# A change to a kernel

A Trainium2 kernel in raw Bass. Each change is traced through the code before it is run; then its result is given, and at the end why.

## The inputs

From the reference program:

~~~python
D_MODEL = 1024
BATCH = 1
SEQ = 2048
DEPTH = 1
N_MIXERS = 2
ATTN_HEADS = 16
ATTN_KV_HEADS = 2
ATTN_HEAD_DIM = 64
WINDOW = 128
BLOCK = 128
ATTN_QKV_WIDTH = (ATTN_HEADS + 2 * ATTN_KV_HEADS) * ATTN_HEAD_DIM
MLSTM_HEADS = 8
MLSTM_QK_DIM = 64
MLSTM_V_DIM = 128
CHUNK = 64
MLSTM_IN_WIDTH = MLSTM_HEADS * (2 * MLSTM_QK_DIM + 2 * MLSTM_V_DIM) + 2 * MLSTM_HEADS
D_FF = 2816
CONV_WIDTH = 3
PLE_DIM = 256
LN_EPS = 1e-5
ALPHA = (2.0 * DEPTH) ** 0.25
BETA = (8.0 * DEPTH) ** -0.25
kernel_name = "hybrid_swa_sink_mlstm_convffn_deepnorm"
N_ATTN_LAYERS = _n_layers_of(0)
N_MLSTM_LAYERS = _n_layers_of(1)
_drawn_inputs = setup_inputs
def setup_inputs(seed: int = 0) -> dict:
    key = jax.random.key(seed)
    ks = jax.random.split(key, 24)
    nrm = lambda k, shape: jax.random.normal(k, shape, jnp.float32)
    NA, NM = N_ATTN_LAYERS, N_MLSTM_LAYERS
    f_bias = jnp.broadcast_to(jnp.linspace(3.0, 6.0, MLSTM_HEADS, dtype=jnp.float32), (NM, MLSTM_HEADS))
    mlstm_b_gates = jnp.concatenate(
        [0.1 * nrm(ks[8], (NM, MLSTM_HEADS)), f_bias + 0.1 * nrm(ks[9], (NM, MLSTM_HEADS))], axis=-1)
    return {
        "x": nrm(ks[0], (BATCH, SEQ, D_MODEL)),
        "p": nrm(ks[1], (DEPTH, BATCH, SEQ, PLE_DIM)),
        "attn_w_qkv": nrm(ks[2], (NA, D_MODEL, ATTN_QKV_WIDTH)) * D_MODEL ** -0.5,
        "attn_b_qkv": 0.02 * nrm(ks[3], (NA, ATTN_QKV_WIDTH)),
        "attn_sinks": 0.5 * nrm(ks[4], (NA, ATTN_HEADS)),
        "attn_w_o": nrm(ks[5], (NA, ATTN_HEADS * ATTN_HEAD_DIM, D_MODEL)) * (ATTN_HEADS * ATTN_HEAD_DIM) ** -0.5 * BETA,
        "mlstm_w_in": nrm(ks[6], (NM, D_MODEL, MLSTM_IN_WIDTH)) * D_MODEL ** -0.5,
        "mlstm_b_gates": mlstm_b_gates,
        "mlstm_w_out": nrm(ks[7], (NM, MLSTM_HEADS * MLSTM_V_DIM, D_MODEL)) * (MLSTM_HEADS * MLSTM_V_DIM) ** -0.5 * BETA,
        "ln1_g": 1.0 + 0.02 * nrm(ks[10], (DEPTH, D_MODEL)),
        "ln1_b": 0.02 * nrm(ks[11], (DEPTH, D_MODEL)),
        "ffn_w_up": nrm(ks[12], (DEPTH, D_MODEL, 2 * D_FF)) * D_MODEL ** -0.5,
        "ffn_conv_w": nrm(ks[13], (DEPTH, CONV_WIDTH, 2 * D_FF)) * CONV_WIDTH ** -0.5,
        "ffn_conv_b": 0.02 * nrm(ks[14], (DEPTH, 2 * D_FF)),
        "ffn_w_down": nrm(ks[15], (DEPTH, D_FF, D_MODEL)) * D_FF ** -0.5 * BETA,
        "ple_w": nrm(ks[16], (DEPTH, PLE_DIM, D_MODEL)) * PLE_DIM ** -0.5,
        "ple_gate_w": nrm(ks[17], (DEPTH, D_MODEL, D_MODEL)) * D_MODEL ** -0.5,
        "ple_gate_b": 0.02 * nrm(ks[18], (DEPTH, D_MODEL)),
        "ln2_g": 1.0 + 0.02 * nrm(ks[19], (DEPTH, D_MODEL)),
        "ln2_b": 0.02 * nrm(ks[20], (DEPTH, D_MODEL)),
    }
def setup_inputs(seed=0):
    import zlib
    import numpy as np
    out = dict(_drawn_inputs(seed))
    spreads = {}
    factors = {'attn_b_qkv': 5.879,
     'attn_sinks': 5.822,
     'ln1_g': 2.987,
     'ln1_b': 2.894,
     'ffn_conv_b': 6.984,
     'ple_gate_b': 64.0,
     'ln2_g': 8.07,
     'ln2_b': 8.379}
    for name, (base, spread) in spreads.items():
        noise = np.random.default_rng([zlib.crc32(name.encode()), seed]).standard_normal(out[name].shape)
        drawn = base * np.exp(spread * noise) if base else spread * noise
        out[name] = __import__('jax').numpy.asarray(drawn.astype(out[name].dtype))
    for name, factor in factors.items():
        out[name] = (out[name] * factor).astype(out[name].dtype)
    return out
~~~

## The kernel

This version passes the check below. Parts that the changes do not touch are left out, as marked.

~~~python
from contextlib import ExitStack
import concourse.bass as bass
from concourse import mybir
F32 = mybir.dt.float32
F32R = mybir.dt.float32r
ALU = mybir.AluOpType
ACT = mybir.ActivationFunctionType
P = 128
SEQ, D = 2048, 1024
HEADS, KV, HD = 16, 2, 64
FF, PLE = 2816, 256
T = 1024
NCH = SEQ // T
TT = T // P
KT = D // P
HALF = 512
PAIRS = HEADS // KV
NF = FF // P
GROUPS = NF // 2
ALPHA = 2.0 ** 0.25
EPS = 1e-5
MASKED = -1e30
U_K, U_V, U_Q, U_O, U_P, U_G, U_F = 0, 1, 2, 10, 18, 20, 28
UNITS = U_F + 3 * NF
RAW_COUNT = (1 + 10 + (UNITS - 12) // 2, 1 + (UNITS - 12) // 2)
def build(nc, x, p, w_qkv, b_qkv, sinks, w_o, ln1_g, ln1_b, w_up, conv_w, conv_b, w_down,
          ple_w, gate_w, gate_b, ln2_g, ln2_b, out):
    x_v = x.rearrange("b (c t p) d -> (b c) p t d", t=TT, p=P)
    p_v = p.rearrange("l b (c t p) d -> (l b c) p t d", t=TT, p=P)
    out_v = out.rearrange("b (c t p) d -> (b c) t p d", t=TT, p=P)
    wqkv_v = w_qkv.rearrange("l (k p) n -> (l p) k n", p=P)
    wo_v = w_o.rearrange("l (two k p) n -> l two p k n", two=KV, p=HD)
    wup_v = w_up.rearrange("l (k p) n -> (l p) k n", p=P)
    wdn_v = w_down.rearrange("l (f p) n -> (l p) f n", p=P)
    wg_v = gate_w.rearrange("l (k p) n -> (l p) k n", p=P)
    wp_v = ple_w.rearrange("l (k p) n -> (l p) k n", p=P)
    with ExitStack() as ctx:
        base = 16512
        ctx.enter_context(nc.sbuf_tensor("arena", [P, (nc.sbuf_usable_end - base) // 4 - 16], F32))
        taken = [base]
        def at(name, shape, dt, offset):
            return nc.alloc_sbuf_tensor_at(name, shape, dt, offset=offset)
        def room(nbytes):
            o = taken[0]
            taken[0] += (nbytes + 31) // 32 * 32
            assert taken[0] <= nc.sbuf_usable_end
            return o
        def small(name, shape, dt=F32):
            n = 4
            for s in shape[1:]:
                n *= s
            return at(name, shape, dt, room(n))
        r1 = room(8 * KT * T)
        xT = [at(f"xT{i}", [P, KT, T], F32R, r1 + 4 * KT * T * i) for i in range(2)]
        r2 = room(8 * KT * T)
        oT = [at(f"oT{i}", [P, PAIRS, T], F32R, r2 + 4 * PAIRS * T * i) for i in range(2)]
# ... lines 57 to 65 left out
        g2_b = at("g2_b", [P, D], F32, r2 + 16384)
        b2_b = at("b2_b", [P, D], F32, r2 + 20480)
        gate_bb = at("gate_bb", [P, D], F32, r2 + 24576)
        half_tmp = at("half_tmp", [P, 2, HALF], F32, r2 + 28672)
# ... lines 70 to 114 left out
        mv = small("mv", [P, TT, 2])
        rstd = small("rstd", [P, TT, 1])
        mhalf = small("mhalf", [P, 1])
        ysum = small("ysum", [P, TT, 1])
        nmean = small("nmean", [P, TT, 1])
        ysq = small("ysq", [P, TT, 1])
        ps = [ctx.enter_context(nc.psum_tensor(f"ps{i}", [P, HALF], F32)) for i in range(8)]
        def sem(name):
            return ctx.enter_context(nc.semaphore(name))
        raw_in = [sem("raw_in0"), sem("raw_in1")]
        w_hi, w_lo, rows_done = sem("w_hi"), sem("w_lo"), sem("rows_done")
        waited = sem("waited")
        const_in, const_ok, turned, cols_ok = sem("const_in"), sem("const_ok"), sem("turned"), sem("cols_ok")
        x_in_ok = [sem("x_in_ok0"), sem("x_in_ok1"), sem("x_in_ok2")]
        x_turned, x_hi, x_lo = sem("x_turned"), sem("x_hi"), sem("x_lo")
        k_ps, k_sum, k_hi, k_lo = sem("k_ps"), sem("k_sum"), sem("k_hi"), sem("k_lo")
        v_ps, v_sum, v_turned, v_ok, masks_ok = sem("v_ps"), sem("v_sum"), sem("v_turned"), sem("v_ok"), sem("masks_ok")
        q_ps, q_sum, q_hi, q_lo = sem("q_ps"), sem("q_sum"), sem("q_hi"), sem("q_lo")
        qk_done, logits_ok, sink_arg, exp_done = sem("qk_done"), sem("logits_ok"), sem("sink_arg"), sem("exp_done")
        rden_ok, prob_ok, prob_turned = sem("rden_ok"), sem("prob_ok"), sem("prob_turned")
        probT_ok = [sem("probT_ok0"), sem("probT_ok1")]
        pv_done, o_hi, o_lo, kv_kept = sem("pv_done"), sem("o_hi"), sem("o_lo"), sem("kv_kept")
        y_in, wo_ps, wo_acc, z_ok = sem("y_in"), sem("wo_ps"), sem("wo_acc"), sem("z_ok")
        gate_in, prod_half, act_hi_half, act_half = (sem("gate_in"), sem("prod_half"), sem("act_hi_half"),
                                                     sem("act_half"))
        p_in_ok, p_turned, p_hi, p_lo = sem("p_in_ok"), sem("p_turned"), sem("p_hi"), sem("p_lo")
        ple_ps, ple_ok, ln1_in, ln2_in = sem("ple_ps"), sem("ple_ok"), sem("ln1_in"), sem("ln2_in")
        z_turned, x1_sum, x1_hi, x1_lo, x1_rows = (sem("z_turned"), sem("x1_sum"), sem("x1_hi"),
                                                   sem("x1_lo"), sem("x1_rows"))
        gate_ps, gate_sum, gate_sig, gate_acc = sem("gate_ps"), sem("gate_sum"), sem("gate_sig"), sem("gate_acc")
        ln1_var, ln1_rstd = sem("ln1_var"), sem("ln1_rstd")
        up_ps, h_ok, conv_g, conv_done, gelu_ok = (sem("up_ps"), sem("h_ok"), sem("conv_g"),
                                                   sem("conv_done"), sem("gelu_ok"))
        prod_ok, act_hi, act_lo = sem("prod_ok"), sem("act_hi"), sem("act_lo")
        down_ps, down_acc = sem("down_ps"), sem("down_acc")
        y_done, y_summed, ln2_mean, ln2_sq = sem("y_done"), sem("y_summed"), sem("ln2_mean"), sem("ln2_sq")
        ln2_scaled, ln2_rstd, ln2_ok, ln2_ok_last, stored = (sem("ln2_scaled"), sem("ln2_rstd"), sem("ln2_ok"),
                                                           sem("ln2_ok_last"), sem("stored"))
        CREDIT = {"w_lo": 1, "up_ps": 3, "q_sum": 2, "q_lo": 2, "qk_done": 5, "logits_ok": 1,
                  "pv_done": 2, "o_lo": 2, "act_lo": 1, "h_ok": 4, "conv_done": 1, "down_ps": 1,
                  "down_acc": 4, "stored": 1}
        CR = CREDIT
        def raw_of(u):
            return 0 if u == 0 or 2 <= u <= 11 else (1 if u == 1 else (u + 1) % 2)
        def raw_turn(u):
            if u < 2:
                return 0
            if u <= 11:
                return u - 1
            return 11 + (u - 13) // 2 if raw_of(u) == 0 else 1 + (u - 12) // 2
        def slot_of(u):
            if u < U_O:
                return u % 2
            if u < U_P:
                return (u - U_O) % 4
            if u < U_F:
                return (u - U_P) % 4
            return (0, 1, 0, 1)[u - U_F] if u < U_F + 4 else (0, 1, 2, 3, 0, 1)[(u - U_F - 4) % 6] if u < UNITS - 2 \
                else 2 + u % 2
        def split(slot):
            return wst[slot]
        def as_k(w):
            return w[:, :].rearrange("p (k m) -> p k m", k=KT)
        def as_2(w):
            return w[:, :].rearrange("p (k n) -> p k n", k=2)
        def wait_apart(eng, s, value):
            eng.wait_ge(s, value)
            eng.sem_inc(waited, 1)
        def f32(ap):
            return ap.bitcast(F32)
        block = ctx.enter_context(nc.Block())
        @block.sync
        def _(sp):
            def stationary(u, wv, col, w_lo_least):
                r = raw_of(u)
                wait_apart(sp, w_lo, w_lo_least)
                d = as_k(raw[r])
                sp.dma_start(d[:, 0:4, :], wv[:, 0:4, bass.ds(col, P)]).then_inc(raw_in[r], 16)
                sp.dma_start(d[:, 4:8, :], wv[:, 4:8, bass.ds(col, P)]).then_inc(raw_in[r], 16)
            def queries(j, w_lo_least):
                wait_apart(sp, w_lo, w_lo_least)
                d = as_k(raw[0])
                for h in range(2):
                    sp.dma_start(d[:, :, h * HD:(h + 1) * HD],
                                 wqkv_v[:, :, bass.ds((j + h * PAIRS) * HD, HD)]).then_inc(raw_in[0], 16)
            def moving_rows(u, wv, k, h, w_lo_least):
                r = raw_of(u)
                wait_apart(sp, w_lo, w_lo_least)
                for i in range(2):
                    sp.dma_start(raw[r][:, i * HALF:(i + 1) * HALF],
                                 wv[:, k + i, h * HALF:(h + 1) * HALF]).then_inc(raw_in[r], 16)
            def out_rows(i, w_lo_least):
                r = raw_of(U_O + i)
                h, k = i // 4, 2 * (i % 4)
                wait_apart(sp, w_lo, w_lo_least)
                for a in range(2):
                    sp.dma_start(as_2(raw[r])[a * HD:(a + 1) * HD, :, :],
                                 wo_v[0, a, :, k:k + 2, h * HALF:(h + 1) * HALF]).then_inc(raw_in[r], 16)
            def down_rows(u, f, w_lo_least):
                r = raw_of(u)
                wait_apart(sp, w_lo, w_lo_least)
                for i in range(2):
                    sp.dma_start(raw[r][:, i * HALF:(i + 1) * HALF],
                                 wdn_v[:, f, i * HALF:(i + 1) * HALF]).then_inc(raw_in[r], 16)
            with sp.Fori(0, NCH) as c:
# ... lines 220 to 257 left out
                sp.dma_start(g2_b[:, :], ln2_g[0, :].partition_broadcast(P)).then_inc(ln2_in, 16)
                sp.dma_start(b2_b[:, :], ln2_b[0, :].partition_broadcast(P)).then_inc(ln2_in, 16)
                with sp.Fori(1, GROUPS) as g:
                    n = n0 + U_F + 4 + (g - 1) * 6
# ... lines 262 to 271 left out
        def _(pe):
            pe.sem_inc(up_ps, CR["up_ps"])
            pe.sem_inc(qk_done, CR["qk_done"])
            pe.sem_inc(pv_done, CR["pv_done"])
            pe.sem_inc(down_ps, CR["down_ps"])
            def mm3(o, a, b, start, stop):
                pe.matmul(o, a[0], b[0], start=start, stop=False, skip_group_check=True)
                pe.matmul(o, a[0], b[1], start=False, stop=False, skip_group_check=True)
                return pe.matmul(o, a[1], b[0], start=False, stop=stop, skip_group_check=True)
            pe.wait_ge(const_ok, 3)
            pe.wait_ge(const_in, 16 * 8)
            for i, n in enumerate((88, 88, 26)):
                pe.transpose(ps[i][:, 0:n], rows[0:n, i, :], ident[0:n, 0:n]).then_inc(turned, 1)
            def x_turn(c, n):
                h, k = n // 8, n % 8
                if n in (0, 4, 8):
                    pe.wait_ge(x_in_ok[n // 4], (c + 1) * 16)
                if n >= 6:
                    pe.wait_ge(x_lo, c * 16 + n - 5)
                for i in range(4):
                    last = pe.transpose(ps[(4, 5, 6, 7, 0, 1)[n % 6]][:, i * P:(i + 1) * P],
                                        x_in[:, 4 * h + i, k * P:(k + 1) * P], ident[:, :])
                last.then_inc(x_turned, 1)
# ... lines 295 to 307 left out
            def project_v(c):
                w = split(slot_of(U_V))
                pe.wait_ge(w_lo, c * UNITS + U_V + 1 + CR["w_lo"])
                for h in range(2):
                    for k in range(KT):
                        last = mm3(ps[4 + h][:, :], [as_k(w[i])[:, k, :] for i in range(2)],
                                   [xT[i][:, k, h * HALF:(h + 1) * HALF] for i in range(2)], k == 0, k == KT - 1)
                    last.then_inc(v_ps, 1)
            def v_turn(c):
                for h in range(2):
                    pe.wait_ge(v_sum, c * 2 + h + 1)
                    for i in range(4):
                        last = pe.transpose(ps[6 + h][:, i * P:(i + 1) * P],
                                            v_tmp[:, (4 * h + i) * P:(4 * h + i + 1) * P], ident[:, :])
                    last.then_inc(v_turned, 1)
            def pair(c, j, par, q, qk, pv, other=None):
                J = c * PAIRS + j
                w = split((par + 1) % 2)
                for b in range(TT):
# ... lines 327 to 360 left out
                    if pv:
# ... lines 362 to 369 left out
                        last.then_inc(pv_done, 1)
            def rows_part(c, u, lhs, kk, k, tiles, first, last_k, done, before=None):
                w = split(slot_of(u))
                for t in tiles:
                    if before:
                        before(t)
                    last = mm3(ps[t][:, :], [lhs[i][:, k, t * P:(t + 1) * P] for i in range(2)],
                               [as_2(w[i])[:, kk, :] for i in range(2)], first, last_k)
                    if last_k:
                        last.then_inc(done, 1)
                return last
            def rows_unit(c, u, lhs, k0, a, first, last_k, done, before=None, between=None):
                pe.wait_ge(w_lo, c * UNITS + u + 1 + CR["w_lo"])
                for kk in range(2):
                    if between:
                        between(k0 + kk)
                    last = rows_part(c, u, lhs, kk, k0 + kk, range(4 * a, 4 * a + 4), first and kk == 0,
                                     last_k and kk == 1, done, before if kk == 0 else None)
                if a == 1 and not last_k:
                    last.then_inc(rows_done, 1)
            def up(c, f, F):
                for a in range(2):
                    w = split(a)
                    pe.wait_ge(w_lo, f["w"] + a)
                    for h in range(2):
                        pe.wait_ge(h_ok, F * 4 + a * 2 + h - 3 + CR["h_ok"])
                        for k in range(KT):
                            last = mm3(ps[2 * a + h][:, :], [as_k(w[i])[:, k, :] for i in range(2)],
                                       [xT[i][:, k, h * HALF:(h + 1) * HALF] for i in range(2)],
                                       k == 0, k == KT - 1)
                        last.then_inc(up_ps, 1)
            def down(c, g, wl, last_group=False):
# ... lines 402 to 405 left out
                G = (c * GROUPS + g) * 16
# ... lines 407 to 416 left out
            with pe.Fori(0, NCH) as c:
# ... lines 418 to 437 left out
                def first_units(b):
                    k = b // 2
                    rows_part(c, U_O + k // 2, oT, k % 2, k, (2 * (b % 2), 2 * (b % 2) + 1), k == 0, False, wo_ps)
                pair(c, 8, 0, False, False, True, first_units)
                for i in range(2):
                    rows_unit(c, U_O + i, oT, 2 * i, 1, i == 0, False, wo_ps,
                              lambda t: pe.wait_ge(o_lo, (c + 1) * 2 * PAIRS + CR["o_lo"] - (t < 7)) if i == 0 else None)
                pe.wait_ge(o_lo, (c + 1) * 2 * PAIRS + CR["o_lo"])
                for a in range(2):
                    for i in range(2, 4):
                        rows_unit(c, U_O + i, oT, 2 * i, a, False, i == 3, wo_ps)
                for a in range(2):
                    for i in range(4):
                        rows_unit(c, U_O + 4 + i, oT, 2 * i, a, i == 0, i == 3, wo_ps,
                                  (lambda t: pe.wait_ge(wo_acc, c * 16 + t + 1)) if i == 0 else None)
                    if a == 0:
                        pe.wait_ge(p_in_ok, (c + 1) * 16)
# ... lines 455 to 464 left out
                        def before(t):
                            if h == 0 and t >= 4:
                                pe.wait_ge(wo_acc, c * 16 + 8 + t + 1)
                            if h == 1:
                                pe.wait_ge(ple_ok, c * 16 + t + 1)
                        rows_unit(c, U_P + h, pT, 0, a, True, True, ple_ps, before)
                def x1_turn(n):
                    h, k = n // 8, n % 8
                    if n < 4:
                        pe.wait_ge(ple_ok, c * 16 + 12 + n + 1)
                    else:
                        pe.wait_ge(x1_sum, c * 16 + n - 3)
                    if k == 0:
                        pe.wait_ge(z_ok, c * 8 + 4 * h + 4)
                    for i in range(4):
                        last = pe.transpose(ps[4 + n % 4][:, i * P:(i + 1) * P],
                                            y[:, 4 * h + i, k * P:(k + 1) * P], ident[:, :])
                    last.then_inc(z_turned, 1)
                for n in range(4):
                    x1_turn(n)
                def turn_between(k):
                    if k > 0:
                        for n in ([3 + k] if k <= 4 else [2 * k - 2, 2 * k - 1]):
                            x1_turn(n)
                    pe.wait_ge(x1_lo, c * 16 + k + 1)
# ... lines 490 to 512 left out
                def group(g):
                    w = c * UNITS + (g - 1) * 6 + U_F + 4 + 1 + CR["w_lo"]
                    up(c, {"w": w}, c * NF + g * 2)
                    down(c, g - 1, w + 3)
                    up(c, {"w": w + 4}, c * NF + g * 2 + 1)
# ... lines 518 to 521 left out
        def _(sc):
# ... lines 523 to 534 left out
            sc.sem_inc(stored, CR["stored"])
            def high(c, u, turn, freed):
                r = raw_of(u)
                sc.wait_ge(raw_in[r], (turn + 1) * 32)
                if freed is not None:
                    sc.wait_ge(*freed)
                sc.activation(split(slot_of(u))[0][:, :], raw[r][:, :], ACT.Copy).then_inc(w_hi, 1)
            def high_of(c, u, freed):
                high(c, u, c * RAW_COUNT[raw_of(u)] + raw_turn(u), freed)
            def up_used(F, a):
                return up_ps, F * 4 + a * 2 + 2 + CR["up_ps"]
            def down_used(G):
                return down_ps, (G + 1) * 16 + CR["down_ps"]
            def rows_used(c, u):
                if U_P <= u < U_G:
                    return ple_ps, c * 16 + (u - U_P + 1) * 8
                i, s, a = (u - U_O, wo_ps, 0) if u < U_P else (u - U_G, gate_ps, 6)
                return (s, c * 16 + (i // 4 + 1) * 8) if i % 4 == 3 else (rows_done, c * 12 + a + i - i // 4 + 1)
            def copy(o, i):
                return sc.activation(o, i, ACT.Copy)
            def pair(c, j, par, q, qk, pv):
                J = c * PAIRS + j
# ... lines 557 to 577 left out
            def q_high(J, half):
                m = J * 2 + half
                sc.wait_ge(q_sum, m + 1 + CR["q_sum"])
                sc.wait_ge(qk_done, (J - 1) * 8 + half * 4 + 4 + CR["qk_done"])
                copy(qT[0][:, half * HALF:(half + 1) * HALF], q_tmp[:, half * HALF:(half + 1) * HALF]).then_inc(q_hi, 1)
            def out_high(J, j, g):
                sc.wait_ge(pv_done, J * 8 + 4 * g + 4 + CR["pv_done"])
                copy(oT[0][:, j, g * HALF:(g + 1) * HALF], ps[6 + g][:, :]).then_inc(o_hi, 1)
            def exps(J, b):
                sc.wait_ge(logits_ok, J * 8 + b + 1 + CR["logits_ok"])
                for h in range(2):
                    sc.activation(logit[:, b, h, :], logit[:, b, h, :], ACT.Exp, bias=negm[:, b, h:h + 1],
                                  scale=-1.0, accum_out=den[:, b, h:h + 1])
                if b % 2 == 1:
                    sc.wait_ge(sink_arg, J * 4 + b // 2 + 1)
                    sc.activation(esink[:, b - 1:b + 1, :], smx[:, b - 1:b + 1, :], ACT.Exp).then_inc(exp_done, 1)
            with sc.Fori(0, NCH) as c:
# ... lines 595 to 616 left out
                sc.wait_ge(kv_kept, c + 1)
                high_of(c, U_O + 2, None)
                high_of(c, U_O + 3, None)
                for i in range(4, 8):
                    high_of(c, U_O + i, rows_used(c, U_O + i - 4))
# ... lines 622 to 636 left out
                def sigmoids(h, a):
                    for t in range(4 * a, 4 * a + 4):
                        sc.wait_ge(gate_sum, c * 16 + h * 8 + t + 1)
                        sc.activation(gate[:, t, :], gate[:, t, :], ACT.Sigmoid).then_inc(gate_sig, 1)
# ... lines 641 to 649 left out
                def copy_h(F, a):
                    for h in range(2):
                        sc.wait_ge(up_ps, F * 4 + a * 2 + h + 1 + CR["up_ps"])
                        if a == 0 and h == 0:
                            sc.wait_ge(conv_done, F + CR["conv_done"])
                        copy(hb[:, a, 2 + h * HALF:2 + (h + 1) * HALF], ps[2 * a + h][:, :]).then_inc(h_ok, 1)
                def do_gelu(F):
                    sc.wait_ge(conv_g, F + 1)
                    sc.activation(gelu[:, :], conv[:, 0, :], ACT.Gelu_apprx_tanh).then_inc(gelu_ok, 1)
                def do_act(F, s, G):
                    sc.wait_ge(prod_ok, F + 1)
                    sc.wait_ge(down_ps, G * 16 + CR["down_ps"])
                    copy(act[0][:, s, :], prod[:, :]).then_inc(act_hi, 1)
                def ffn_high(g, i):
                    u = U_F + 4 + i
                    if i in (2, 3):
                        freed = down_used(c * GROUPS + g - 2)
                    else:
                        freed = up_used(c * NF + 2 * g - (1 if i < 2 else 0), i % 2)
                    high(c, u, c * RAW_COUNT[raw_of(u)] + raw_turn(u) + (g - 1) * 3, freed)
                F = c * NF
# ... lines 671 to 680 left out
                ffn_high(1, 1)
                do_gelu(F + 1)
                do_act(F + 1, 1, c * GROUPS)
                def group(g, last):
                    F = c * NF + g * 2
                    ffn_high(g, 2)
                    ffn_high(g, 3)
                    copy_h(F, 0)
                    ffn_high(g, 4)
                    copy_h(F, 1)
                    ffn_high(g, 5)
                    do_gelu(F)
                    do_act(F, 0, c * GROUPS + g)
                    if last:
                        high_of(c, UNITS - 2, None)
                        high_of(c, UNITS - 1, None)
                    copy_h(F + 1, 0)
                    if not last:
                        ffn_high(g + 1, 0)
                        copy_h(F + 1, 1)
                        ffn_high(g + 1, 1)
                        do_gelu(F + 1)
                        do_act(F + 1, 1, c * GROUPS + g)
                    else:
                        do_gelu(F + 1)
                        copy_h(F + 1, 1)
                        for s, ok, done in ((slice(0, HALF), prod_half, act_hi_half), (slice(HALF, T), prod_ok, act_hi)):
                            sc.wait_ge(ok, c + 1 if ok is prod_half else F + 2)
                            copy(act[0][:, 1, s], prod[:, s]).then_inc(done, 1)
                with sc.Fori(1, GROUPS - 1) as g:
                    group(g, False)
                group(GROUPS - 1, True)
                def store(t):
                    if t < TT - 1:
                        sc.wait_ge(ln2_ok, c * (TT - 1) + t + 1)
                    else:
                        sc.wait_ge(ln2_ok_last, c + 1)
                    sc.dma_start(out_v[c, t, :, :], y[:, t, :]).then_inc(stored, 16)
                def squares(t):
                    sc.wait_ge(ln2_mean, c * 8 + t + 1)
                    sc.activation(scrap[:, t % 2, :], y[:, t, :], ACT.Square, bias=nmean[:, t, :],
                                  accum_out=ysq[:, t, :]).then_inc(ln2_sq, 1)
                for t in range(TT):
                    sc.wait_ge(y_done, c * 8 + t + 1)
                    sc.activation(y[:, t, :], y[:, t, :], ACT.Copy, accum_out=ysum[:, t, :]).then_inc(y_summed, 1)
                    if t >= 1:
                        squares(t - 1)
                    if t >= 3:
                        store(t - 3)
                squares(TT - 1)
                for t in range(TT - 3, TT):
                    store(t)
            sc.wait_ge(stored, NCH * TT * 16 + CR["stored"])
        @block.vector
        def _(ve):
            ve.sem_inc(q_sum, CR["q_sum"])
            ve.sem_inc(logits_ok, CR["logits_ok"])
            ve.sem_inc(o_lo, CR["o_lo"])
            ve.sem_inc(conv_done, CR["conv_done"])
            ve.sem_inc(down_acc, CR["down_acc"])
            def own():
                ve.drain()
            def copy(o, i):
                return ve.tensor_copy(o, i)
            ve.memset(first[:, :], MASKED)
            ve.memset(h_tail[:, :, :, :], 0.0)
            for i in range(PAIRS):
                for h in range(2):
                    ve.memset(slopes[:, i, h:h + 1], 2.0 ** (-8.0 * (i + h * PAIRS + 1) / HEADS))
            for i in range(2):
                ve.wait_ge(turned, i + 1)
                for a in range(2):
                    ve.tensor_copy(cw[:, :, :, 2 * i + a].rearrange("p f g -> p g f"),
                                   ps[i][:, 44 * a:44 * a + 44].rearrange("p (g f) -> p g f", g=2)).then_inc(cols_ok, 1 if a else 0) \
                        if a else ve.tensor_copy(cw[:, :, :, 2 * i + a].rearrange("p f g -> p g f"),
                                                 ps[i][:, 44 * a:44 * a + 44].rearrange("p (g f) -> p g f", g=2))
            ve.wait_ge(turned, 3)
            copy(cols[:, :], ps[2][:, 0:26]).then_inc(cols_ok, 1)
            own()
            ve.tensor_scalar(nsink_b[:, :, :], sink_b[:, :, :], -1.0, None, ALU.mult)
            ve.tensor_scalar(bq8[:, :], cols[:, 16:24], HD ** -0.5, None, ALU.mult)
            def q_add(J, j, half):
                m = J * 2 + half
                ve.wait_ge(q_lo, m - 1 + CR["q_lo"])
                ve.wait_ge(q_ps, m + 1)
                ve.tensor_scalar(q_tmp[:, half * HALF:(half + 1) * HALF], ps[2 + half][:, :], HD ** -0.5,
                                 bq8[:, bass.ds(j, 1)], ALU.mult, ALU.add).then_inc(q_sum, 1)
            def out_low(J, j, g):
                ve.wait_ge(o_hi, J * 2 + g + 1)
                ve.tensor_tensor(oT[1][:, j, g * HALF:(g + 1) * HALF], ps[6 + g][:, :],
                                 f32(oT[0][:, j, g * HALF:(g + 1) * HALF]), ALU.subtract).then_inc(o_lo, 1)
            def inverse(J, g):
                s = slice(2 * g, 2 * g + 2)
                ve.wait_ge(exp_done, J * 4 + g + 1)
                ve.tensor_tensor(den[:, s, :], den[:, s, :], esink[:, s, :], ALU.add)
                own()
                ve.reciprocal(rden[:, s, :], den[:, s, :]).then_inc(rden_ok, 1)
            def bias_first(j):
                copy(nslope[:, :], slopes[:, j, :])
                own()
                for h in range(2):
                    ve.scalar_tensor_tensor(bias[:, 0, h, :], negdist[:, :], nslope[:, h:h + 1],
                                            mask[:, 0, :], ALU.mult, ALU.add)
            def bias_rest(j):
                own()
                copy(psink[:, :], sink_b[:, :, j])
                copy(pnsink[:, :], nsink_b[:, :, j])
                for h in range(2):
                    ve.scalar_tensor_tensor(bias[:, 1, h, :], negdist[:, :], nslope[:, h:h + 1],
                                            mask[:, 1, :], ALU.mult, ALU.add)
                own()
            def pair(c, j, par, q, qk, pv, pv2):
                J = c * PAIRS + j
                for b in range(TT):
                    slot = b % 2
                    if pv and slot == 0:
                        ve.wait_ge(prob_turned, (J - 1) * 8 + b + 1)
                        ve.wait_ge(pv_done, (J - 1) * 8 + b - 1 + CR["pv_done"])
                        copy(probT[:, 0, :, :, :].rearrange("p a h q -> p (a h q)"), ps[4][:, :]).then_inc(probT_ok[0], 1)
                    if pv and b == 4:
                        out_low(J - 1, j - 1, 0)
                    if qk:
                        wait_apart(ve, qk_done, J * 8 + b + 1 + CR["qk_done"])
                        for h in range(2):
                            last = ve.tensor_tensor_reduce(logit[:, b, h, :], ps[h][:, 0:2 * P],
                                                           bias[:, min(b, 1), h, :], -1.0, pnsink[:, h:h + 1],
                                                           ALU.add, ALU.min, negm[:, b, h:h + 1])
                        last.then_inc(logits_ok, 1)
                    if b == 0 and qk:
                        q_add(J, j, 1)
                    if pv2 and b == 0:
                        out_low(J - 2, j - 2, 1)
                    if b == 4 and q:
                        q_add(J + 1, j + 1, 0)
                    if b == 2 and q:
                        bias_first(j + 1)
                    if pv and b == 1:
                        inverse(J - 1, 3)
                    if qk and b % 2 == 1:
                        if b > 1:
                            inverse(J, b // 2 - 1)
                        else:
                            own()
                        ve.tensor_tensor(smx[:, b - 1:b + 1, :], negm[:, b - 1:b + 1, :],
                                         psink[:, :].unsqueeze(1).to_broadcast([P, 2, 2]), ALU.add).then_inc(sink_arg, 1)
                if q:
                    bias_rest(j + 1)
            def ln_stats(c, t):
                for h in range(2):
                    ve.bn_stats(stats[:, t % 2, h, :], y[:, t, h * HALF:(h + 1) * HALF])
                own()
                return ve.bn_aggr(mv[:, t, :], stats[:, t % 2, :, :])
            def conv_taps(a, o, n):
                ve.tensor_scalar(conv[:, a, o:o + n], hb[:, a, o + 2:o + n + 2], cwt[:, a, 2:3], cwt[:, a, 3:4],
                                 ALU.mult, ALU.add)
                for w in (1, 0):
                    own()
                    last = ve.scalar_tensor_tensor(conv[:, a, o:o + n], hb[:, a, o + w:o + n + w], cwt[:, a, w:w + 1],
                                                   conv[:, a, o:o + n], ALU.mult, ALU.add)
                return last
            def ffn_tile_last(c, F):
                copy(cwt[:, :, :], cw[:, NF - 1, :, :])
                copy(hb[:, :, 0:2], h_tail[:, NF - 1, :, :])
                own()
                ve.wait_ge(h_ok, F * 4 + 2 + CR["h_ok"])
                conv_taps(0, 0, T).then_inc(conv_g, 1)
                for h in range(2):
                    s = slice(h * HALF, (h + 1) * HALF)
                    ve.wait_ge(h_ok, F * 4 + 3 + h + CR["h_ok"])
                    conv_taps(1, h * HALF, HALF)
                    own()
                    if h == 0:
                        ve.wait_ge(gelu_ok, F + 1)
                        ve.wait_ge(act_lo, F + CR["act_lo"])
                    ve.tensor_tensor(prod[:, s], gelu[:, s], conv[:, 1, s], ALU.mult).then_inc(prod_ok if h else prod_half, 1)
                    if h:
                        copy(h_tail[:, NF - 1, :, :], hb[:, :, T:T + 2]).then_inc(conv_done, 1)
                        ve.wait_ge(act_hi, F + 1)
                    else:
                        ve.wait_ge(act_hi_half, c + 1)
                    ve.tensor_tensor(act[1][:, 1, s], prod[:, s], f32(act[0][:, 1, s]),
                                     ALU.subtract).then_inc(act_lo if h else act_half, 1)
            def ffn_tile(c, f, F, between):
                copy(cwt[:, :, :], cw[:, f, :, :])
                copy(hb[:, :, 0:2], h_tail[:, f, :, :])
                own()
                for a in range(2):
                    ve.wait_ge(h_ok, F * 4 + a * 2 + 2 + CR["h_ok"])
                    last = conv_taps(a, 0, T)
                    if a == 0:
                        last.then_inc(conv_g, 1)
                    else:
                        between(0, 2)
                copy(h_tail[:, f, :, :], hb[:, :, T:T + 2]).then_inc(conv_done, 1)
                own()
                ve.wait_ge(gelu_ok, F + 1)
                ve.wait_ge(act_lo, F + CR["act_lo"])
                ve.tensor_tensor(prod[:, :], gelu[:, :], conv[:, 1, :], ALU.mult).then_inc(prod_ok, 1)
                between(2, 16)
            with ve.Fori(0, NCH) as c:
# ... lines 881 to 886 left out
                for h in range(2):
                    s = slice(h * HALF, (h + 1) * HALF)
                    ve.wait_ge(k_ps, c * 2 + h + 1)
                    ve.tensor_scalar(k_tmp[:, s], ps[2 + h][:, :], cols[:, 24:25], None, ALU.add).then_inc(k_sum, 1)
                for h in range(2):
                    s = slice(h * HALF, (h + 1) * HALF)
# ... lines 893 to 895 left out
                for h in range(2):
                    ve.wait_ge(v_ps, c * 2 + h + 1)
                    ve.tensor_scalar(v_tmp[:, h * HALF:(h + 1) * HALF], ps[4 + h][:, :], cols[:, 25:26], None,
                                     ALU.add).then_inc(v_sum, 1)
                wait_apart(ve, masks_ok, (c + 1) * 5)
                pair(c, -1, 1, True, False, False, False)
# ... lines 902 to 915 left out
                def residual(n):
                    h, t = n // 8, n % 8
                    s = slice(h * HALF, (h + 1) * HALF)
                    ve.wait_ge(wo_ps, c * 16 + n + 1)
                    ve.scalar_tensor_tensor(y[:, t, s], y[:, t, s], ALPHA, ps[t][:, :], ALU.mult,
                                            ALU.add).then_inc(wo_acc, 1)
                def norm(t):
                    ve.wait_ge(ln1_rstd, c * 8 + t + 1)
                    ve.tensor_scalar(y[:, t, :], y[:, t, :], mv[:, t, 0:1], rstd[:, t, :],
                                     ALU.subtract, ALU.mult).then_inc(z_ok, 1)
                def norms(a):
                    for t in range(4 * a, 4 * a + 4):
                        ln_stats(c, t).then_inc(ln1_var, 1)
                        if t > 4 * a:
                            norm(t - 1)
                    norm(4 * a + 3)
                for n in range(12):
                    residual(n)
                for n in range(4):
# ... lines 935 to 937 left out
                    ve.tensor_tensor(pT[1][:, k, s], ps[n][:, :], f32(pT[0][:, k, s]), ALU.subtract).then_inc(p_lo, 1)
                own()
                norms(0)
                for n in range(12, 16):
                    residual(n)
                own()
                norms(1)
                def x1_add(n):
                    ve.wait_ge(z_turned, c * 16 + n + 1)
                    if n >= 2:
                        ve.wait_ge(x1_lo, c * 16 + n - 1)
                    ve.tensor_scalar(half_tmp[:, n % 2, :], ps[4 + n % 4][:, :], cols[:, n % 8:n % 8 + 1],
                                     cols[:, 8 + n % 8:9 + n % 8], ALU.mult, ALU.add).then_inc(x1_sum, 1)
                x1_add(0)
                for n in range(16):
# ... lines 953 to 960 left out
                for h in range(2):
                    s = slice(h * HALF, (h + 1) * HALF)
                    for a in range(2):
                        tiles = range(4 * a, 4 * a + 4)
                        for t in tiles:
                            ve.wait_ge(gate_ps, c * 16 + h * 8 + t + 1)
                            ve.tensor_tensor(gate[:, t, :], ps[t][:, :], gate_bb[:, s], ALU.add).then_inc(gate_sum, 1)
                        for t in tiles:
                            ve.wait_ge(gate_sig, c * 16 + h * 8 + t + 1)
                            ve.tensor_tensor(gate[:, t, :], gate[:, t, :], ple[:, t, s], ALU.mult)
                        own()
                        for t in tiles:
                            ve.wait_ge(x1_rows, c * 8 + t + 1)
                            ve.scalar_tensor_tensor(y[:, t, s], y[:, t, s], ALPHA, gate[:, t, :],
                                                    ALU.mult, ALU.add).then_inc(gate_acc, 1)
                        own()
                def nothing(a, b):
                    pass
                def down_add(g):
                    def some(a, b):
                        for n in range(a, b):
                            t, h = n // 2, n % 2
                            s = slice(h * HALF, (h + 1) * HALF)
                            ve.wait_ge(down_ps, (c * GROUPS + g) * 16 + n + 1 + CR["down_ps"])
                            ve.tensor_tensor(y[:, t, s], y[:, t, s], ps[4 + n % 4][:, :], ALU.add).then_inc(down_acc, 1)
                    return some
                ffn_tile(c, 0, c * NF, nothing)
                ffn_tile(c, 1, c * NF + 1, nothing)
                with ve.Fori(1, GROUPS - 1) as g:
                    ffn_tile(c, g * 2, c * NF + g * 2, down_add(g - 1))
                    ffn_tile(c, g * 2 + 1, c * NF + g * 2 + 1, nothing)
                ffn_tile(c, NF - 2, (c + 1) * NF - 2, down_add(GROUPS - 2))
                ffn_tile_last(c, (c + 1) * NF - 1)
                wait_apart(ve, ln2_in, (c + 1) * 32)
                last_add = down_add(GROUPS - 1)
                def scale(t):
                    ve.wait_ge(ln2_sq, c * 8 + t + 1)
                    ve.scalar_tensor_tensor(y[:, t, :], y[:, t, :], nmean[:, t, :], g2_b[:, :],
                                            ALU.add, ALU.mult).then_inc(ln2_scaled, 1)
                for t in range(TT):
                    last_add(2 * t, 2 * t + 2)
                    own()
                    ve.sem_inc(y_done, 1)
                    if t >= 2:
                        scale(t - 2)
                scale(TT - 2)
                scale(TT - 1)
                own()
                ve.wait_ge(ln2_rstd, c + 1)
                ve.scalar_tensor_tensor(y[:, TT - 1, :], y[:, TT - 1, :], rstd[:, TT - 1, :], b2_b[:, :],
                                        ALU.mult, ALU.add).then_inc(ln2_ok_last, 1)
        @block.gpsimd
        def _(gp):
            gp.sem_inc(w_lo, CR["w_lo"])
            gp.sem_inc(q_lo, CR["q_lo"])
            gp.sem_inc(act_lo, CR["act_lo"])
            gp.memset(mhalf[:, :], -0.5)
            gp.memset(ident[:, :], 0.0).then_inc(const_ok, 1)
            for i in range(2):
                gp.memset(f32(kT[i][:, 0:P]), 0.0)
            gp.memset(v[:, 0, :], 0.0).then_inc(const_ok, 1)
            gp.wait_ge(const_ok, 2)
            gp.affine_select(out=ident[:, :], in_=ident[:, :], compare_op=ALU.not_equal, fill=1.0, base=0,
                             pattern=[[-1, P]], channel_multiplier=1).then_inc(const_ok, 1)
            def low_of(c, u):
                r, w = raw_of(u), split(slot_of(u))
                gp.wait_ge(w_hi, c * UNITS + u + 1)
                gp.tensor_tensor(w[1][:, :], raw[r][:, :], f32(w[0][:, :]), ALU.subtract).then_inc(w_lo, 1)
            def q_low(J, half):
                s = slice(half * HALF, (half + 1) * HALF)
                gp.wait_ge(q_hi, J * 2 + half + 1)
                gp.tensor_tensor(qT[1][:, s], q_tmp[:, s], f32(qT[0][:, s]), ALU.subtract).then_inc(q_lo, 1)
            def inverse_deviation(c, t, var_ok):
                wait_apart(gp, var_ok, c * 8 + t + 1)
                gp.tensor_scalar(rstd[:, t, :], mv[:, t, 1:2], EPS, None, ALU.add)
                gp.drain()
                return gp.tensor_tensor(rstd[:, t, :], rstd[:, t, :], mhalf[:, :], ALU.pow)
            def normalise(J, g):
                gp.wait_ge(rden_ok, J * 4 + g + 1)
                for b in (2 * g, 2 * g + 1):
                    gp.tensor_tensor(logit[:, b, :, :], logit[:, b, :, :],
                                     rden[:, b, :].unsqueeze(2).to_broadcast([P, 2, 2 * P]), ALU.mult).then_inc(prob_ok, 1)
            def pair(c, j, par, q, qk, pv):
                J = c * PAIRS + j
# ... lines 1045 to 1058 left out
            with gp.Fori(0, NCH) as c:
                for u in (U_K, U_V):
                    low_of(c, u)
                gp.wait_ge(cols_ok, 3)
                wait_apart(gp, stored, c * TT * 16 + CR["stored"])
                gp.iota(negdist[:, :], pattern=[[1, 2 * P]], base=-P, channel_multiplier=-1,
                        allow_small_or_imprecise_dtypes=True).then_inc(masks_ok, 1)
# ... lines 1066 to 1072 left out
                wait_apart(gp, masks_ok, c * 5 + 4)
                gp.tensor_scalar(mask[:, 0, 0:P], mask[:, 0, 0:P], first[:, :], None, ALU.add).then_inc(masks_ok, 1)
                for u in (U_Q, U_Q + 1):
                    low_of(c, u)
# ... lines 1077 to 1094 left out
                for t in range(TT):
                    if t % 4 == 0:
                        gp.wait_ge(z_turned, c * 16 + 2 * t + 8)
                    gp.tensor_tensor(y[:, t, :], y[:, t, :], g1_b[:, :], ALU.mult)
                    gp.drain()
                    gp.tensor_tensor(y[:, t, :], y[:, t, :], b1_b[:, :], ALU.add).then_inc(x1_rows, 1)
                    if t >= 4:
                        low_of(c, U_G + t)
                low_of(c, U_F)
                low_of(c, U_F + 1)
                def act_low(F, s):
                    gp.wait_ge(act_hi, F + 1)
                    gp.tensor_tensor(act[1][:, s, :], prod[:, :], f32(act[0][:, s, :]), ALU.subtract).then_inc(act_lo, 1)
                def ffn_low(g, i):
                    u = U_F + 4 + i
                    w = split(slot_of(u))
                    gp.wait_ge(w_hi, c * UNITS + U_F + 4 + (g - 1) * 6 + i + 1)
                    gp.tensor_tensor(w[1][:, :], raw[raw_of(u)][:, :], f32(w[0][:, :]), ALU.subtract).then_inc(w_lo, 1)
                F = c * NF
                low_of(c, U_F + 2)
                low_of(c, U_F + 3)
                act_low(F, 0)
                ffn_low(1, 0)
                ffn_low(1, 1)
                act_low(F + 1, 1)
                def group(g, last):
                    F = c * NF + g * 2
                    for i in range(2, 6):
                        ffn_low(g, i)
                    act_low(F, 0)
                    if last:
                        low_of(c, UNITS - 2)
                        low_of(c, UNITS - 1)
                    else:
                        ffn_low(g + 1, 0)
                        ffn_low(g + 1, 1)
                        act_low(F + 1, 1)
                with gp.Fori(1, GROUPS - 1) as g:
                    group(g, False)
                group(GROUPS - 1, True)
                def mean(t):
                    wait_apart(gp, y_summed, c * 8 + t + 1)
                    gp.tensor_scalar(nmean[:, t, :], ysum[:, t, :], -1.0 / D, None, ALU.mult).then_inc(ln2_mean, 1)
                def deviation(t):
                    wait_apart(gp, ln2_sq, c * 8 + t + 1)
                    gp.tensor_scalar(rstd[:, t, :], ysq[:, t, :], 1.0 / D, EPS, ALU.mult, ALU.add)
                    gp.drain()
                    return gp.tensor_tensor(rstd[:, t, :], rstd[:, t, :], mhalf[:, :], ALU.pow)
                def shift(t):
                    wait_apart(gp, ln2_scaled, c * 8 + t + 1)
                    gp.tensor_scalar(y[:, t, :], y[:, t, :], rstd[:, t, :], None, ALU.mult)
                    gp.drain()
                    gp.tensor_tensor(y[:, t, :], y[:, t, :], b2_b[:, :], ALU.add).then_inc(ln2_ok, 1)
                for t in range(TT):
                    mean(t)
                    if t >= 1:
                        deviation(t - 1)
                        gp.drain()
                    if t >= 2:
                        shift(t - 2)
                deviation(TT - 1).then_inc(ln2_rstd, 1)
                shift(TT - 2)
_INS = ["x", "p", "attn_w_qkv", "attn_b_qkv", "attn_sinks", "attn_w_o", "ln1_g", "ln1_b", "ffn_w_up", "ffn_conv_w",
        "ffn_conv_b", "ffn_w_down", "ple_w", "ple_gate_w", "ple_gate_b", "ln2_g", "ln2_b"]
def kernel(**inputs):
    import numpy as np
    import concourse.bacc as bacc
    from concourse.bass_utils import run_bass_kernel_spmd
    nc = bacc.Bacc("TRN2", target_bir_lowering=False, num_devices=1)
    arrays, args = {}, []
    for name in _INS:
        a = np.ascontiguousarray(inputs[name])
        arrays[f"in_{name}"] = a
        args.append(nc.dram_tensor(f"in_{name}", a.shape, mybir.dt.from_np(a.dtype), kind="ExternalInput").ap())
    args.append(nc.dram_tensor("result", (1, SEQ, D), F32, kind="ExternalOutput").ap())
    build(nc, *args)
    r = run_bass_kernel_spmd(nc, [arrays], core_ids=[0])
    return r.results[0]["result"]
~~~

## The check

Each version is built for the chip and then run in the instruction-level simulator with its race detector on. The run must end, and the outputs must be finite and agree with the reference within bounds. A version can fail by a data race, a semaphore race, a deadlock, NaN or inf, wrong values, a read of memory that it has not written, or a refusal by the build. The simulator fills memory that was never written with NaN and refuses most reads of bytes that still belong to an earlier tile.

## Change 1, to the kernel above

~~~diff
--- before.py
+++ after.py
@@ -20,6 +20,8 @@
 ALPHA = 2.0 ** 0.25
 EPS = 1e-5
 MASKED = -1e30
+LN2_POOL = (0, 1, 3, 5)
+LN2_DVE = tuple(t for t in range(TT) if t not in LN2_POOL)
 U_K, U_V, U_Q, U_O, U_P, U_G, U_F = 0, 1, 2, 10, 18, 20, 28
 UNITS = U_F + 3 * NF
 RAW_COUNT = (1 + 10 + (UNITS - 12) // 2, 1 + (UNITS - 12) // 2)
@@ -148,8 +150,8 @@
         prod_ok, act_hi, act_lo = sem("prod_ok"), sem("act_hi"), sem("act_lo")
         down_ps, down_acc = sem("down_ps"), sem("down_acc")
         y_done, y_summed, ln2_mean, ln2_sq = sem("y_done"), sem("y_summed"), sem("ln2_mean"), sem("ln2_sq")
-        ln2_scaled, ln2_rstd, ln2_ok, ln2_ok_last, stored = (sem("ln2_scaled"), sem("ln2_rstd"), sem("ln2_ok"),
-                                                           sem("ln2_ok_last"), sem("stored"))
+        ln2_scaled, ln2_rstd, ln2_part = sem("ln2_scaled"), sem("ln2_rstd"), sem("ln2_part")
+        ln2_ok_pool, ln2_ok_dve, stored = sem("ln2_ok_pool"), sem("ln2_ok_dve"), sem("stored")
         CREDIT = {"w_lo": 1, "up_ps": 3, "q_sum": 2, "q_lo": 2, "qk_done": 5, "logits_ok": 1,
                   "pv_done": 2, "o_lo": 2, "act_lo": 1, "h_ok": 4, "conv_done": 1, "down_ps": 1,
                   "down_acc": 4, "stored": 1}
@@ -711,10 +713,8 @@
                     group(g, False)
                 group(GROUPS - 1, True)
                 def store(t):
-                    if t < TT - 1:
-                        sc.wait_ge(ln2_ok, c * (TT - 1) + t + 1)
-                    else:
-                        sc.wait_ge(ln2_ok_last, c + 1)
+                    ok, tiles = (ln2_ok_pool, LN2_POOL) if t in LN2_POOL else (ln2_ok_dve, LN2_DVE)
+                    sc.wait_ge(ok, c * len(tiles) + tiles.index(t) + 1)
                     sc.dma_start(out_v[c, t, :, :], y[:, t, :]).then_inc(stored, 16)
                 def squares(t):
                     sc.wait_ge(ln2_mean, c * 8 + t + 1)
@@ -997,18 +997,20 @@
                     ve.wait_ge(ln2_sq, c * 8 + t + 1)
                     ve.scalar_tensor_tensor(y[:, t, :], y[:, t, :], nmean[:, t, :], g2_b[:, :],
                                             ALU.add, ALU.mult).then_inc(ln2_scaled, 1)
-                for t in range(TT):
-                    last_add(2 * t, 2 * t + 2)
+                def finish(t):
+                    ve.wait_ge(ln2_rstd, c * 8 + t + 1)
+                    ve.scalar_tensor_tensor(y[:, t, :], y[:, t, :], rstd[:, t, :], b2_b[:, :],
+                                            ALU.mult, ALU.add).then_inc(ln2_ok_dve, 1)
+                for t in range(TT + 3):
+                    if t < TT:
+                        last_add(2 * t, 2 * t + 2)
                     own()
-                    ve.sem_inc(y_done, 1)
-                    if t >= 2:
+                    if t < TT:
+                        ve.sem_inc(y_done, 1)
+                    if t - 3 in LN2_DVE:
+                        finish(t - 3)
+                    if 2 <= t < TT + 2:
                         scale(t - 2)
-                scale(TT - 2)
-                scale(TT - 1)
-                own()
-                ve.wait_ge(ln2_rstd, c + 1)
-                ve.scalar_tensor_tensor(y[:, TT - 1, :], y[:, TT - 1, :], rstd[:, TT - 1, :], b2_b[:, :],
-                                        ALU.mult, ALU.add).then_inc(ln2_ok_last, 1)
         @block.gpsimd
         def _(gp):
             gp.sem_inc(w_lo, CR["w_lo"])
@@ -1139,21 +1141,25 @@
                     wait_apart(gp, ln2_sq, c * 8 + t + 1)
                     gp.tensor_scalar(rstd[:, t, :], ysq[:, t, :], 1.0 / D, EPS, ALU.mult, ALU.add)
                     gp.drain()
-                    return gp.tensor_tensor(rstd[:, t, :], rstd[:, t, :], mhalf[:, :], ALU.pow)
+                    gp.tensor_tensor(rstd[:, t, :], rstd[:, t, :], mhalf[:, :], ALU.pow).then_inc(ln2_rstd, 1)
+                def times_rstd(t):
+                    wait_apart(gp, ln2_scaled, c * 8 + t + 1)
+                    wait_apart(gp, ln2_rstd, c * 8 + t + 1)
+                    gp.tensor_scalar(y[:, t, :], y[:, t, :], rstd[:, t, :], None, ALU.mult).then_inc(ln2_part, 1)
                 def shift(t):
-                    wait_apart(gp, ln2_scaled, c * 8 + t + 1)
-                    gp.tensor_scalar(y[:, t, :], y[:, t, :], rstd[:, t, :], None, ALU.mult)
-                    gp.drain()
-                    gp.tensor_tensor(y[:, t, :], y[:, t, :], b2_b[:, :], ALU.add).then_inc(ln2_ok, 1)
+                    gp.wait_ge(ln2_part, c * len(LN2_POOL) + LN2_POOL.index(t) + 1)
+                    gp.tensor_tensor(y[:, t, :], y[:, t, :], b2_b[:, :], ALU.add).then_inc(ln2_ok_pool, 1)
+                steps = [(f, t) for t in LN2_POOL for f in (times_rstd, shift)]
                 for t in range(TT):
                     mean(t)
+                    if t >= 2 and steps:
+                        step, tile = steps.pop(0)
+                        step(tile)
                     if t >= 1:
                         deviation(t - 1)
-                        gp.drain()
-                    if t >= 2:
-                        shift(t - 2)
-                deviation(TT - 1).then_inc(ln2_rstd, 1)
-                shift(TT - 2)
+                deviation(TT - 1)
+                for step, tile in steps:
+                    step(tile)
 _INS = ["x", "p", "attn_w_qkv", "attn_b_qkv", "attn_sinks", "attn_w_o", "ln1_g", "ln1_b", "ffn_w_up", "ffn_conv_w",
         "ffn_conv_b", "ffn_w_down", "ple_w", "ple_gate_w", "ple_gate_b", "ln2_g", "ln2_b"]
 def kernel(**inputs):
~~~

### Trace

1. The diff, in order.
   - Constants: `LN2_POOL = (0, 1, 3, 5)`. `LN2_DVE` filters range(8), giving (2, 4, 6, 7).
   - Semaphores: `ln2_ok` and `ln2_ok_last` go; `ln2_part`, `ln2_ok_pool` and `ln2_ok_dve` come; `ln2_rstd` stays.
   - ScalarE `store(t)`: waits on the pool or DVE semaphore at `c * 4 + index + 1`, then stores `y[:, t, :]`.
   - VectorE tail: new `finish(t)` reads `y`, `rstd` and `b2_b`; the loop runs 11 trips, with `finish(t - 3)` ahead of `scale(t - 2)`.
   - GpSimd `deviation`: the pow now always increments `ln2_rstd`.
   - GpSimd `shift` is split into `times_rstd` (increments `ln2_part`) and `shift` (increments `ln2_ok_pool`).
   - GpSimd loop: `steps` holds eight entries, one popped per trip from t = 2; the rest run after `deviation(TT - 1)`.

2. Build questions. `TT` is defined above the new constants, so both tuples form. The semaphore total grows by one (two names out, three in); the Trainium skill gives 256 per NeuronCore, and the printed declarations come nowhere near that. `finish` has the operand form of the removed last-tile instruction: SBUF tensors `y` and `b2_b`, with `rstd[:, t, :]` as a [P, 1] scalar. `times_rstd` and `shift` use the old GpSimd operands, all in SBUF. No buffer is added. Nothing here gives a refusal.

3. VectorE order, chunk c = 0. Trip t does `last_add`, `own()`, `y_done` + 1, perhaps `finish(t - 3)`, then `scale(t - 2)`.
   - `scale(2)` is at t = 4; `finish(2)` is at t = 5, after the drain of t = 5.
   - `finish(4)` is at t = 7 and `finish(6)` at t = 9.
   - `scale(7)` is at t = 9 and `finish(7)` at t = 10, with `own()` between.
   Does a finish read `y` before its scale has landed? No: each pair has `own()` between. `b2_b` was covered by `wait_apart(ve, ln2_in, (c + 1) * 32)` before the loop.

4. `rstd` across engines. `finish(2)` waits `ln2_rstd` >= 3. Increments come only from the pow in `deviation`, in order 0, 1, 2, and every later pow follows a `gp.drain()` in its own deviation. Value 3 therefore means tile 2's pow has completed. Removing the drain after `deviation(t - 1)` leaves `times_rstd` waiting on `ln2_rstd` itself, which covers that read. `shift` reads the `y` that `times_rstd` wrote, under the wait on `ln2_part`. That closes the data orderings reached early in the chunk.

5. GpSimd schedule by hand; `steps` is times 0, shift 0, times 1, shift 1, times 3, shift 3, times 5, shift 5.
   - t = 0: mean 0.
   - t = 1: mean 1, deviation 0.
   - t = 2: mean 2, times 0, deviation 1.
   - t = 3: mean 3, shift 0, deviation 2.
   - t = 4: mean 4, times 1, deviation 3.
   - t = 5: mean 5, shift 1, deviation 4.
   - t = 6: mean 6, times 3, deviation 5.
   - t = 7: mean 7, shift 3, deviation 6.
   - After: deviation 7, times 5, shift 5.
   The old loop ran shift 1 in trip 3; it now runs in trip 5, behind `mean(5)`.

6. ScalarE schedule. Its loop is unchanged: wait `y_done`, copy with `y_summed` + 1, `squares(t - 1)` for t >= 1, `store(t - 3)` for t >= 3. So store 0 is in trip 3, store 1 in trip 4 and store 2 in trip 5. Each store has a blocking `sc.wait_ge`, and ScalarE's program does not pass it until it is met. Question: does any store wait on a GpSimd step that needs a later ScalarE trip?

7. Store 0, ScalarE trip 3: needs `ln2_ok_pool` >= 1, from shift 0 in GpSimd trip 3. Ahead of it, mean 3 needs `y_summed` >= 4, which ScalarE trip 3 gives before its store. times 0 needs `ln2_scaled` >= 1 from `scale(0)` in VectorE trip 2, which needs `ln2_sq` >= 1 from `squares(0)` in ScalarE trip 1. It also needs `ln2_rstd` >= 1 from deviation 0. This store passes.

8. Store 1, ScalarE trip 4. By then `y_summed` is 5, and `squares(3)` has had `ln2_mean` = 4 from mean 3. Then `store(1)` waits on `ln2_ok_pool` at 0 * 4 + 1 + 1 = 2. Value 1 came from shift 0; value 2 comes only from shift 1.
   Shift 1 stands in GpSimd trip 5 behind `mean(5)`, which opens with `wait_apart(gp, y_summed, c * 8 + t + 1)`, that is `y_summed` >= 6.
   The sixth increment is ScalarE trip 5's copy, `then_inc(y_summed, 1)`, which is after `store(1)` in program order.
   ScalarE waits for GpSimd's shift 1; GpSimd waits for ScalarE's sixth sum. That is a cycle.

9. Can anything break it? `CREDIT` holds neither `y_summed` nor `ln2_ok_pool`, and no `sem_inc` on either is printed in the opening lines of the GpSimd block. The three new names are born in this diff, and `ln2_ok_pool` is incremented only in `shift`. `y_summed` is incremented in the printed ScalarE loop alone, once per trip. The parts of `pair`, `down` and `project_k` that are left out belong to earlier stages. The GpSimd loop is unrolled in program order, with `mean(t)` ahead of `step(tile)`, so shift 1 cannot overtake. The cycle stands.

10. What VectorE does meanwhile. In trip 5, `finish(2)` gets `ln2_rstd` = 3 from deviation 2 in GpSimd trip 3, and `scale(3)` gets `ln2_sq` = 4 from `squares(3)`. In trip 6, `scale(4)` needs `ln2_sq` >= 5 from `squares(4)` in ScalarE trip 5, which is never reached. VectorE stops too, and nothing it does releases the other two.

11. Does a race come sooner? Up to the stall, `mean` writes a separate `nmean` column per tile, `scrap` alternates by t % 2 as before, and times 1 waits for `ln2_scaled` >= 2 and `ln2_rstd` >= 2. Store 0 reads `y[:, 0, :]` after shift 0's increment. Each new semaphore has one incrementing engine with rising counts. No unordered pair is met first.

12. Weighing. The orderings of `y`, `rstd` and `b2_b` close through the semaphores and the drains. The fault is the cycle of step 8, in the first chunk, independent of timing: `store(1)` sits ahead of the sum that GpSimd needs before shift 1. The forecast is a run that stops in the final normalisation of chunk 0, with ScalarE, GpSimd and VectorE all waiting.

Verdict before the run: it deadlocks (chance of passing: 3 in 100).

### Result

The version deadlocked.

~~~text
DeadlockException: Deadlock detected!
simulate(): machine quiescent with 6 timeline(s) still parked — deadlock:
  Core 0: PL waits for ACT, ACT waits for PL.
  The program has branches, so an instruction said to be still to come may never run.
  Core 0: PL is stuck at I-7526 (EventSemaphore, just before kernel.py:1139): y_summed (Sem180) is 5 and must be >= 6. ACT I-5025 (Activation, kernel.py:725) adds 1 on each pass of its loop, and ACT is stuck in that loop at I-7747; 7 more instructions would add to it.
  Core 0: ACT is stuck at I-7747 (FusedRegOps, just before kernel.py:718): ln2_ok_pool (Sem186) is 1 and must be >= 2. PL I-7506 (TensorTensor, kernel.py:1151) adds 1 on each pass of its loop, and PL is stuck in that loop at I-7526; 3 more instructions would add to it.
  Core 0: SP is stuck at I-172 (EventSemaphore, just before kernel.py:200): w_lo (Sem103) is 95 and must be >= 96. PL I-6972 (TensorTensor, kernel.py:1030) adds 1 on each pass of its loop, and PL is stuck in that loop at I-7526; 41 more instructions would add to it.
  Core 0: PE is stuck at I-7620 (FusedRegOps, just before kernel.py:294): down_acc (Sem178) is 178 and must be >= 180. DVE I-6577 (TensorTensor, kernel.py:985) adds 1 on each pass of its loop, and DVE is stuck in that loop at I-6920; 47 more instructions would add to it.
  Core 0: DVE is stuck at I-6920 (TensorScalarPtr, kernel.py:998): ln2_sq (Sem182) is 4 and must be >= 5. ACT I-5031 (Activation, kernel.py:721) adds 1 on each pass of its loop, and ACT is stuck in that loop at I-7747; 7 more instructions would add to it.
~~~

## Trying a fix

Step 8 names this cycle: PL, held with `y_summed` at 5 of 6, cannot reach shift 1, while ACT stands in `store(1)` with `ln2_ok_pool` at 1 of 2. The repair must put ACT's sixth sum before that store; moving stores one trip later keeps the new split.

~~~diff
--- before.py
+++ after.py
@@ -726,8 +726,8 @@
                     if t >= 1:
                         squares(t - 1)
-                    if t >= 3:
-                        store(t - 3)
+                    if t >= 4:
+                        store(t - 4)
                 squares(TT - 1)
-                for t in range(TT - 3, TT):
+                for t in range(TT - 4, TT):
                     store(t)
             sc.wait_ge(stored, NCH * TT * 16 + CR["stored"])
~~~

Store 1 now follows the sixth sum, and store 3 follows the eighth, which mean 7 needs before shift 3. Store 2 needs `finish(2)`, whose inputs are ready by then. Stores 4 to 7 follow `squares(TT - 1)`, so deviation 7 and shift 5 can run. Eight stores per chunk remain, so `stored` counts agree. The remaining risk is a race late in the chunk or in chunk 1, which the stall hid. Chance of passing: 90 in 100.

The patched version passed the check.

With the stores moved, the check finds no further fault; the version was not run on a chip. The patch cures the cycle and keeps the tile split. It moves every in-loop store, 0 to 4, later, though by the code only stores 1 and 3 needed it. Running the popped step ahead of `mean(t)` looks like another place to mend, untested. By the code the sixth sum then need not come before `store(1)`, so the "must" in the try is too strict.

## Why change 1 failed

The rule, from the code, is that a blocking wait must not precede work its producer needs. Before the change `shift(t - 2)` stood in GpSimd trip t and the store of the same tile in ScalarE trip t + 1, so no in-loop store waited on a GpSimd step that stood behind a sum of a later ScalarE trip. A chip would hang as well: each engine runs its own in-order stream, and the Trainium skill's page on debugging hangs lists unsatisfiable semaphore waits as a cause.

The trace in hindsight. The forecast was right. Step 8 decided it, resting on the schedules of steps 5 and 6. Step 10 is borne out as well: `scale(4)` needs `ln2_sq` >= 5, and the run stopped at 4. Recount of VectorE's progress: 4 of credit, 160 from ten earlier groups and 14 from trips 0 to 6 give the reported `down_acc` of 178. Step 12 names three stopped engines; the message adds SP and PE. The trace stopped at the first cycle: in the failing version `store(3)`, in ScalarE trip 6, would meet the same fault, since `shift(3)` stands behind `mean(7)`, which needs the sum of trip 7; the patched version puts `store(3)` in trip 7, after that sum. Step 9 takes it that no left-out line raises `y_summed` or `ln2_ok_pool`; the message agrees, naming one adding instruction for each.

To carry over. When work on one engine is spread over more loop trips, tabulate for each tile the trip that produces it and the trip in which another engine blocks on it, and check that neither the producer nor anything ahead of it waits, directly or through a third engine, for work that the blocked engine does only after that wait.
